# A change to a kernel

A Trainium2 kernel in raw Bass. Each change is traced through the code before it is run; then its result is given, and at the end why.

## The inputs

From the reference program:

~~~python
D_MODEL = 1024
BATCH = 1
SEQ = 512
DEPTH = 2
CHUNK = 64
Q_BLOCK = 128
EPS = 1e-6
MLA_HEADS = 6
MLA_Q_RANK = 256
MLA_KV_RANK = 128
MLA_NOPE = 64
MLA_ROPE = 32
MLA_V = 64
ROPE_THETA = 10000.0
DIFF_HEADS = 6
DIFF_QK = 32
DIFF_V = 2 * DIFF_QK
CH_HEADS = 4
CH_HD = 64
CH_LEFT = 8
CH_BAND = (CH_LEFT + 1) * CHUNK
REL_MAX = 256
N_REL = REL_MAX + CHUNK
MLA_WIDTH = MLA_HEADS * MLA_V
DIFF_WIDTH = DIFF_HEADS * DIFF_V
CH_WIDTH = CH_HEADS * CH_HD
MIX_WIDTH = MLA_WIDTH + DIFF_WIDTH + CH_WIDTH
IN_MLA = MLA_Q_RANK + MLA_KV_RANK + MLA_ROPE
IN_DIFF = 2 * DIFF_HEADS * 2 * DIFF_QK + DIFF_HEADS * DIFF_V
IN_CH = 3 * CH_WIDTH
IN_WIDTH = IN_MLA + IN_DIFF + IN_CH
D_FF = 2816
CONV_W = 3
DEPTH_2 = 1
N_HEADS_ATTN = 8
HEAD_DIM = 64
D_ATTN = N_HEADS_ATTN * HEAD_DIM
D_SSM = D_MODEL // 2
SSM_GROUP = 16
N_SSM_GROUPS = D_SSM // SSM_GROUP
SSM_STATE = 64
DT_MIN = 1e-3
DT_MAX = 1e-1
N_EXPERT_GROUPS = 4
EXPERTS_PER_GROUP = 8
TOP_K = 2
D_EXPERT = D_MODEL // 4
def setup_inputs(seed=0):
    out = dict(first_inputs(seed))
    for name, value in second_inputs(seed + 1).items():
        if name != "x":
            out[name + "_2"] = value
    return out
def setup_inputs(seed=0):
    import zlib
    import numpy as np
    out = dict(_drawn_inputs(seed))
    spreads = {}
    factors = {'mla_q_norm': 3.001,
     'mla_kv_norm': 2.957,
     'diff_norm': 3.172,
     'mla_out_norm': 2.887,
     'chunk_out_norm': 4.49,
     'norm_mix_g_2': 2.827,
     'q_norm_g_2': 7.855,
     'k_norm_g_2': 5.667,
     'ssm_A_re_2': 64.0,
     'ssm_B_im_2': 2.765,
     'ssm_C_re_2': 2.673,
     'b_router_group_2': 29.057,
     'b_router_expert_2': 8.0,
     'ssm_C_im_2': 2.835,
     'norm_ffn_g_2': 3.905}
    for name, (base, spread) in spreads.items():
        noise = np.random.default_rng([zlib.crc32(name.encode()), seed]).standard_normal(out[name].shape)
        drawn = base * np.exp(spread * noise) if base else spread * noise
        out[name] = __import__('jax').numpy.asarray(drawn.astype(out[name].dtype))
    for name, factor in factors.items():
        out[name] = (out[name] * factor).astype(out[name].dtype)
    return out
~~~

## The kernel

This version passes the check below. Parts that the changes do not touch are left out, as marked.

~~~python
import math
from contextlib import ExitStack
import concourse.bass as bass
from concourse import mybir
F32 = mybir.dt.float32
F32R = mybir.dt.float32r
I32 = mybir.dt.int32
ALU = mybir.AluOpType
ACT = mybir.ActivationFunctionType
AX_X = mybir.AxisListType.X
P = 128
T = 512
D = 1024
KD = D // P
NQ = T // P
LAYERS = 2
# ... lines 17 to 24 left out
CH_SCALE = CH_HD ** -0.5
# ... lines 26 to 28 left out
SLOT = 2 * KD * P
# ... lines 30 to 55 left out
PAR = {}
# ... lines 57 to 63 left out
CON = {}
# ... lines 65 to 137 left out
FINAL, FFN2 = 2 * LAYERS, 2 * LAYERS + 1
X_PARTS = 4
def squares_at(i, k, part=0):
    return SQUARES_AT[i] + ((2 * k + part) if i == FINAL else k) + 1
def sums_at(i, k, part=0):
    return SUMS_AT[i] + ((2 * (k - 1) + part) if i == FINAL else k - 1) + 1
# ... lines 144 to 173 left out
EG, EPG = 4, 8
NE = EG * EPG
DE = D // 4
NR = EG + NE
# ... lines 178 to 187 left out
EXPERT_WORDS = KD * 2 * DE + 2 * D
CON2 = {}
_at = 0
for _name, _n in (("mix_norm", KD), ("ffn_norm", KD), ("q_gain", 1), ("k_gain", 1), ("b_forget", 1), ("d_skip", YT),
                  ("a_re", ST), ("a_im", ST), ("log_dt", ST), ("w_f", KD * FH), ("w_router", KD * NR), ("b_router", NR),
                  ("causal", P), ("before", P), ("place", 2 * NQ), ("base", NE), ("falling", NE), ("index", P), ("partition", 1), ("spare", 1), ("more_at", LISTS)):
    CON2[_name] = (_at, _at + _n)
# ... lines 195 to 210 left out
W2_SPLITS, H2_SPLITS = LAYERS * (BLOCKS_PROJ + BLOCKS_OUT + JF + BLOCKS_FFN_OUT), LAYERS * 3 * KD
# ... lines 212 to 214 left out
RING0 = LAYERS * LAYER_BLOCKS // RING * 16
assert LAYERS * LAYER_BLOCKS % RING == 0
# ... lines 217 to 227 left out
def second_outputs():
    out = [("norm2", 0), ("norm2", 1)]
# ... lines 230 to 237 left out
        out.append(MID_TILES[FIRST_QK + t])
        if t == 1:
            out += [("C", ST - 2), ("C", ST - 1), ("f", 0)]
        elif t >= 2:
            out.append(("qk_sum", t - 2))
    out += [("qk_sum", 6), ("glu", 0), ("qk_sum", 7)]
# ... lines 244 to 251 stand in the diff
PLACE2 = {name: n + 1 for n, name in enumerate(SECOND_OUT)}
SECOND0 = (LAYERS + 1) * PER_LAYER
def done2(*name):
    return SECOND0 + PLACE2[name]
def last_use2(n):
    if n == B2_U:
# ... lines 258 to 274 left out
assert TILE_OF_PAIR == tuple(k for lo, hi in OUT_NORM_TILES for k in range(lo, hi))
def build(nc, a, out):
    with ExitStack() as ctx:
# ... lines 278 to 292 left out
        con2 = sb("con2", [P, CON2_W])
# ... lines 294 to 369 left out
        def square_tiles(i, part=0):
            if i == FFN2:
                return late_square[:, 0:T], (late_square[:, T:2 * T], rstd[:, 0, :])
            if part:
                return rstd[:, 0, :], (sum_tiles[3], sum_tiles[4])
            return sum_tiles[0], (sum_tiles[1], sum_tiles[2])
# ... lines 376 to 405 left out
        for n in range(BLOCKS_OUT2):
            lo = (1 - n % 2) * SLOT
# ... lines 408 to 411 left out
        ht = [ring[tc // 2][:, tc % 2 * D:(tc % 2 + 1) * D] for tc in range(NQ)]
# ... lines 413 to 419 left out
        xgt = rstd.rearrange("p c t -> p (c t)")
# ... lines 421 to 427 left out
        rs = sb("rs", [P, 24, NQ])
        logits = sb("logits", [P, NQ, NR])
# ... lines 430 to 445 left out
        bank = [ctx.enter_context(nc.psum_tensor(f"bank{b}", [P, T], F32)) for b in range(8)]
        def c(name, n=None):
            lo, hi = CON[name]
            return con[:, lo:hi] if n is None else con[:, lo + n:lo + n + 1]
        def c2(name, n=None):
            lo, hi = CON2[name]
            return con2[:, lo:hi] if n is None else con2[:, lo + n:lo + n + 1]
        def g(name, n):
            lo = PAR[name][0]
            return par[:, lo + n:lo + n + 1]
        pe_done = sem("pe_done")
# ... lines 457 to 462 left out
        summed = sem("summed")
# ... lines 464 to 472 left out
        squares = sem("squares")
        logs = sem("logs")
        rstd_ready = sem("rstd_ready")
        normed = sem("normed")
# ... lines 477 to 527 left out
        qk_filled = sem("qk_filled")
# ... lines 529 to 555 left out
        x_added2 = sem("x_added2")
        r_step = sem("r_step")
# ... lines 558 to 560 left out
        block_expert = sem("block_expert")
        turned_out = sem("turned_out")
# ... lines 563 to 573 left out
        x_turned = sem("x_turned")
# ... lines 575 to 592 left out
        def _(sp):
# ... lines 594 to 605 left out
            for l in range(LAYERS):
# ... lines 607 to 611 left out
                if l == 0:
                    sp.dma_start(con2[:], a["con2"]).then_inc(con2_in, 16)
# ... lines 614 to 642 left out
            def load2(n, src):
                if n >= RING:
                    sp.wait_ge(pe_done, done2(*last_use2(n - RING)))
                else:
                    sp.wait_ge(pe_done, done(LAYERS - 1, *last_use(n - RING + LAYER_BLOCKS)))
                sp.dma_start(ring[n % RING][:], src).then_inc(arrived[n % RING], 16)
            load2(B2_U, a["w2_in"][0])
            sp.wait_ge(pe_done, done(LAYERS - 1, *last_use(B2_S - RING + LAYER_BLOCKS)))
# ... lines 651 to 665 left out
            def load_down(e):
                slot = e % FIXED_SLOTS
                sp.dma_start(expert_part(e, KD * 2 * DE, 2 * D), a["experts"][e, :, KD * 2 * DE:]).then_inc(expert_down_in[slot], 16)
# ... lines 669 to 680 left out
            sp.wait_ge(pe_done, done2("norm2", 2))
# ... lines 682 to 685 left out
            for n in range(SPARE):
# ... lines 687 to 692 left out
                sp.dma_start(expert_part(NE + n, KD * 2 * DE, 2 * D), a["experts"][e, :, KD * 2 * DE:]).then_inc(expert_down_in[slot], 16)
# ... lines 694 to 719 left out
        def _(pe):
            order = []
            def finish(ins, *name):
                order.append(name)
                return ins.then_inc(pe_done, 1)
# ... lines 725 to 727 left out
            def norm_sum(i, dst, *name, part=0):
                acc, pair = square_tiles(i, part)
                pe.wait_ge(summed, sums_at(i, KD - 2, part))
                pe.matmul(dst[:], c("ones"), acc, start=True, stop=False)
                pe.wait_ge(squares, squares_at(i, KD - 1, part))
                finish(pe.matmul(dst[:], c("ones"), pair[(KD - 1) % 2], start=False, stop=True), *name)
            pe.sem_inc(pe_done, PER_LAYER)
            pe.wait_ge(con_in, 16)
            for l in range(LAYERS):
                if l:
                    norm_sum(l * 2, bank[7], "norm", 0)
                else:
                    for k in range(KD):
                        pe.wait_ge(squares, squares_at(0, k))
# ... lines 742 to 773 left out
                def token_tile(b, tc):
# ... lines 775 to 777 left out
                    tok = slice(tc * P, (tc + 1) * P)
# ... lines 779 to 949 left out
            def mid_tile(i):
# ... lines 951 to 963 left out
                if name == "v":
                    for tc in range(2 * (i % 2), 2 * (i % 2) + 2):
                        part_, tok = dst[:, tc % 2 * 256:(tc % 2 + 1) * 256], slice(tc * P, (tc + 1) * P)
# ... lines 967 to 1040 left out
            for m in range(KD):
# ... lines 1042 to 1045 left out
                for k in range(YT):
                    if m == 0:
                        pe.wait_ge(h_split, SSM_SPLIT + k + 1)
                    ins = three2(bank[m % 2][:], n, slice((m % 4 * YT + k) * P, (m % 4 * YT + k + 1) * P),
                                 h_low[:, 4 + k, :], us_high[:, k, :], k == 0, k == YT - 1)
                finish(ins, "pssm", m)
            for name in attention2_order():
                step, n = name[0], name[1]
                if step == "scores2":
# ... lines 1055 to 1064 left out
                    finish(pe.matmul(s[:, 0:nk], qa[:, hd, i * P:(i + 1) * P], ka[:, hd, 0:nk], start=True, stop=True),
                           "scores2", n)
                elif step == "turn2":
# ... lines 1068 to 1071 left out
                    for kc in range(i + 1):
                        ins = pe.transpose(bank[3 + n % 2][:, kc * P:(kc + 1) * P], probs2[:, n % PBUF2, kc * P:(kc + 1) * P], c("ident"))
                    finish(ins, "turn2", n)
                else:
# ... lines 1076 to 1084 left out
                    finish(ins, "heads2", n, kc)
            for m in range(KD):
                n = B2_PATTN + m // 4
                pe.wait_ge(w_split, REST_SPLIT + m // 4 + 2)
                if m >= 2:
                    pe.wait_ge(mix_step, m - 1)
                for k in range(4):
                    if m == 0:
                        pe.wait_ge(h_split, ATTN_SPLIT + k + 1)
# ... lines 1094 to 1099 stand in the diff
                if m >= 2:
                    pe.wait_ge(x_added2, m - 1)
                for k in range(KD):
                    if m == 0:
                        pe.wait_ge(h_split, MIXED_SPLIT + k + 1)
# ... lines 1105 to 1125 stand in the diff
                ins = pe.matmul(bank[0][:, 0:NE], c("ones"), rt[:, 4, j, :], start=j == 0, stop=j == NQ - 1)
            finish(ins, "count", 0)
            for tc in range(NQ):
                for j in range(tc + 1):
                    ins = pe.matmul(bank[1][:, tc * NE:(tc + 1) * NE], c("ones") if j < tc else c2("before"), rt[:, 4, j, :],
                                    start=j == 0, stop=j == tc)
                finish(ins, "rank", tc)
            pe.wait_ge(chosen_at, 2)
            for n in range(2 * NQ):
                ins = pe.matmul(bank[2][:, 0:LISTS], chosen[:, n * P:(n + 1) * P],
                                chosen[:, 2 * NQ * P + n * LISTS:2 * NQ * P + (n + 1) * LISTS],
# ... lines 1137 to 1142 stand in the diff
            def x_turn(p):
                if isinstance(p, int):
                    pe.wait_ge(gathered[p % 2], p // 2 * 16 + 16)
                else:
                    pe.wait_ge(gathered_more, p * 16 - 16 * STEPS)
                rows = xg[p % 2 if isinstance(p, int) else 0]
                for hf in range(2):
                    if not (isinstance(p, int) and p == 0):
                        pe.wait_ge(x_turned, p * 2 + (hf - 1))
                    for k in range(4):
                        ins = pe.transpose(bank[hf][:, k * P:(k + 1) * P], rows[:, (4 * hf + k) * P:(4 * hf + k + 1) * P], c("ident"))
                    ins.then_inc(x_turn_done, 1)
            def gate_up(p, at=None):
                pe.wait_ge(x_turned, p * 2 + 2)
# ... lines 1157 to 1165 left out
                for k in range(KD):
                    if at is None:
                        for s in range(2):
                            ins = pe.matmul(bank[2][s * ROWS:(s + 1) * ROWS, :], xgt[:, k * P + s * ROWS:k * P + (s + 1) * ROWS],
                                            expert_part(2 * p + s, k * 2 * DE, 2 * DE), start=k == 0, stop=k == KD - 1)
                    else:
                        ins = pe.matmul(bank[2][:], xgt[:, k * P:(k + 1) * P], experts[:, bass.ds(at + k * 2 * DE, 2 * DE)],
                                        start=k == 0, stop=k == KD - 1)
                ins.then_inc(gated, 1)
            def h_turn(p):
                pe.wait_ge(hidden, p + 1)
                for k in range(2):
                    ins = pe.transpose(bank[4][:, k * P:(k + 1) * P], hh[:, 1, k * P:(k + 1) * P], c("ident"))
                ins.then_inc(h_turn_done, 1)
            def down(p, at=None):
# ... lines 1181 to 1190 left out
                for hf in range(2):
                    for k in range(2):
                        w = KD * 2 * DE + k * D + hf * T
                        if at is None:
                            for s in range(2):
                                ins = pe.matmul(bank[5 + hf][s * ROWS:(s + 1) * ROWS, :], hgt[:, k * P + s * ROWS:k * P + (s + 1) * ROWS],
# ... lines 1197 to 1234 left out
        def _(pool):
# ... lines 1236 to 1278 left out
            for l in range(LAYERS):
# ... lines 1280 to 1289 left out
                with pool.Fori(l * (ST // LAYERS), (l + 1) * (ST // LAYERS)) as st:
# ... lines 1291 to 1294 left out
            pool.wait_ge(pe_done, done(LAYERS - 1, "ffn_out", KD - 1))
# ... lines 1296 to 1311 left out
            pool.memset(qa[FD:P, :, :], 1.0).then_inc(qk_filled, 1)
            pool.memset(ka[FD:P, :, :], 0.0).then_inc(qk_filled, 1)
            pool.wait_ge(qk_filled, 2)
            pool.memset(ka[FD:FD + 1, :, :], 1.0).then_inc(qk_filled, 1)
            pool.wait_ge(qk_filled, 3)
            pool.wait_ge(f_step, 8)
            pool.dma_start(qa[FD:FD + 1, :, :], fg[3][0:FH, :]).then_inc(cum_in, 16)
            pool.dma_start(ka[FD + 1:FD + 2, :, :], fg[4][0:FH, :]).then_inc(cum_in, 16)
# ... lines 1320 to 1325 stand in the diff
            pool.wait_ge(pe_done, done2("w_out2", KD - 1))
            pool.memset(xg[0], 0.0).then_inc(spare_zero, 1)
            pool.wait_ge(spare_zero, 1)
            pool.dma_start(hrows_d[T:T + 1, :], xg[0][0:1, :]).then_inc(hrows_out, 16)
            for tc in range(NQ):
                pool.wait_ge(turned_out, 2 * (tc + 1))
                pool.dma_start(hrows_d[tc * P:(tc + 1) * P, :], ht[tc]).then_inc(hrows_out, 16)
# ... lines 1333 to 1369 left out
        def _(act):
            def root(i):
                act.activation(rstd[:, 0, :], bank[7][:], ACT.Ln, scale=1.0 / D, bias=c("eps")).then_inc(logs, 1)
                act.wait_ge(logs, i + 1)
                act.activation(rstd[:, 1, :], rstd[:, 0, :], ACT.Exp, scale=-0.5).then_inc(rstd_ready, 1)
            def square(i, k, part=0):
                acc, pair = square_tiles(i, part)
                if k >= 3:
                    act.wait_ge(summed, sums_at(i, k - 2, part))
                act.activation(pair[k % 2] if k else acc, x[:, k, :], ACT.Square, scale=c("final_norm", k) if part else 1.0)\
                   .then_inc(squares, 1)
            act.preload_act_table_set("natural_log_exp_and_others")
            act.wait_ge(con_in, 16)
            for k in range(KD):
                act.wait_ge(x_in[k * X_PARTS // KD], 16)
                act.activation(h[:, k, :], x[:, k, :], ACT.Square).then_inc(squares, 1)
            for l in range(LAYERS):
                def split_high(n, par_, words=SLOT):
                    act.wait_ge(w_lowered, n + (l * SPLITS + 1))
                    act.activation(w_high[par_][:, 0:words], w_part[par_][:, 0:words], ACT.Copy).then_inc(w_split, 1)
# ... lines 1390 to 1394 left out
                for k in range(KD):
                    act.wait_ge(h_lowered, l * (3 * KD) + (k + 1))
                    act.activation(h_high[:, k, :], h_part[:, k, :], ACT.Copy).then_inc(h_split, 1)
                act.wait_ge(lam_step, l * 5 + 2)
                act.activation(lam[:, 2:4], lam[:, 0:2], ACT.Exp).then_inc(lam_exp, 1)
                if l == 0:
                    act.wait_ge(con2_in, 16)
                    act.activation(s5[:, 15, :], c2("log_dt"), ACT.Exp).then_inc(s5_act, 1)
                for t in range(14):
                    if l == 0 and t == 3:
                        act.wait_ge(s5_step, 2)
                        act.activation(s5r, s5a[:, 0, :], ACT.Exp).then_inc(s5_act, 1)
# ... lines 1407 to 1412 left out
                    if t < 3:
                        act.activation(cqkv[:, t, :], bank[t % 4][:], ACT.Copy).then_inc(feature_out, 1)
                    elif t == 3:
                        act.wait_ge(roped, l * (MLA_H + 2) + 1)
                        act.activation(stat[:, 0, 0:1], c("eps"), ACT.Copy).then_inc(feature_out, 1)
# ... lines 1418 to 1420 left out
                    else:
                        scale = 1.0 if 7 <= t < 10 or t >= 12 else (c("diff_q", t - 4) if t < 7 else CH_SCALE)
                        dst = {4: 0, 5: 1, 6: 2, 7: 3, 8: 4, 9: 5, 10: 6, 11: 7, 12: 8, 13: 9}[t]
                        act.activation(qk[:, dst, :], bank[t % 4][:], ACT.Copy, scale=scale).then_inc(feature_out, 1)
                    if t % 2 and t < 13:
                        split_high((t + 3) // 2, (t + 3) // 2 % 2)
                def mla_roots():
                    act.wait_ge(pe_done, done(l, "sum_q", 0))
                    act.activation(tmp[2][:], bank[4][:], ACT.Ln, scale=1.0 / Q_RANK, bias=c("eps")).then_inc(mla_logs, 1)
                    act.wait_ge(pe_done, done(l, "sum_kv", 0))
                    act.activation(tmp[3][:], bank[3][:], ACT.Ln, scale=1.0 / KV_RANK, bias=c("eps")).then_inc(mla_logs, 1)
                    act.wait_ge(mla_logs, l * 2 + 2)
                    act.activation(tmp[2][:], tmp[2][:], ACT.Exp, scale=-0.5).then_inc(mla_rstd, 1)
                    act.activation(tmp[3][:], tmp[3][:], ACT.Exp, scale=-0.5).then_inc(mla_rstd, 1)
                def up_copy(name, n):
                    act.wait_ge(pe_done, done(l, name, n))
                    if name == "uq":
                        act.activation(qm[0:NOPE, n, :], bank[6][0:NOPE, :], ACT.Copy, scale=MLA_SCALE).then_inc(uq_out, 1)
                    else:
                        act.activation(km[0:NOPE, n, :], bank[6][0:NOPE, :], ACT.Copy).then_inc(uq_out, 1)
                def turn(t):
# ... lines 1442 to 1450 left out
                    act.activation(pt[pair % 2 * 2 + hd % 2][:, 0:i + 1, i * P:(i + 1) * P],
                                   bank[3 + t % 2][:, 0:(i + 1) * P].rearrange("p (c q) -> p c q", q=P),
                                   ACT.Copy).then_inc(turned, 1)
                copied = 0
                for u, (kind, hd, m, i) in enumerate(MAPS):
# ... lines 1456 to 1460 left out
                    act.activation(probs[u % PBUF][:, 0:nk], probs[u % PBUF][:, 0:nk], ACT.Exp, bias=stat[:, 0, u:u + 1],
                                   scale=-1.0, accum_out=rsum[:, u:u + 1]).then_inc(exped, 1)
# ... lines 1463 to 1483 left out
                for n, (lo, hi) in enumerate(OUT_NORM_TILES):
                    act.wait_ge(pe_done, done(l, "out_norm", n))
                    width = 64 if hi == lo + 1 else (hi - lo) * P
                    act.activation(orst[n][:], bank[n][:], ACT.Ln, scale=1.0 / width, bias=c("eps")).then_inc(out_logs, 1)
                for n in range(5):
                    act.wait_ge(out_logs, l * 5 + (n + 1))
                    act.activation(orst[n][:], orst[n][:], ACT.Exp, scale=-0.5).then_inc(out_rstd, 1)
                split_high(BLOCKS_PROJ + 1, 1)
                for p, k in enumerate(TILE_ORDER[1]):
                    act.wait_ge(h_lowered, l * (3 * KD) + (KD + p + 1))
                    act.activation(h_high[:, k, :], h_part[:, k, :], ACT.Copy).then_inc(h_split, 1)
# ... lines 1495 to 1503 left out
                def conv_tap(j, par_, ready, free):
                    for s in range(2):
# ... lines 1506 to 1508 left out
                        act.activation(conv[2 * par_ + s], bank[2 * par_ + s][:], ACT.Identity,
                                       scale=conv_g(2, s, j), bias=conv_g(3, s, j)).then_inc(conv_base, 1)
# ... lines 1511 to 1513 left out
                def conv_g(tap, s, j):
                    lo = PAR["conv_w"][0] + tap * 2 * JF + s * JF
# ... lines 1516 to 1519 left out
                for k in range(KD):
                    act.wait_ge(h_lowered, l * (3 * KD) + (2 * KD + k + 1))
                    act.activation(h_high[:, k, :], h_part[:, k, :], ACT.Copy).then_inc(h_split, 1)
# ... lines 1523 to 1533 left out
                def act_high_parts(lo, hi):
                    for n in range(lo, hi):
                        act.wait_ge(act_lowered, l * JF + (n + 1))
                        act.activation(act_high[n], act_part[n], ACT.Copy).then_inc(act_split, 1)
# ... lines 1538 to 1571 left out
            act.activation(bmat.rearrange("p a c n -> p (a c n)"), ring[B2_S % RING][:, 0:2 * ST * SPC], ACT.Copy).then_inc(b_copied, 1)
            act.wait_ge(w_lowered, F_SPLIT)
            act.activation(wf_split[:, 0, :], wf_part[:, 0, :], ACT.Copy).then_inc(w_split, 1)
            act.wait_ge(pe_done, done2("norm2", 0))
            act.activation(sum_tiles[0], bank[7][:], ACT.Ln, scale=1.0 / D, bias=c("eps")).then_inc(final_log, 1)
            act.wait_ge(final_log, 1)
            act.activation(sum_tiles[1], sum_tiles[0], ACT.Exp, scale=-1.0).then_inc(final_act, 1)
            act.activation(rstd[:, 1, :], sum_tiles[0], ACT.Exp, scale=-0.5).then_inc(final_act, 1)
            act.wait_ge(final_step, 1)
            act.activation(sum_tiles[1], sum_tiles[2], ACT.Ln, scale=1.0 / D, bias=c("eps")).then_inc(final_log, 1)
            act.wait_ge(final_log, 2)
            act.activation(sum_tiles[3], sum_tiles[1], ACT.Exp, scale=-0.5).then_inc(final_act, 1)
            def mid_weights(b):
                act.wait_ge(w_lowered, MID_SPLIT + b)
                act.activation(mid_high[b % 2][:], mid_part[b % 2], ACT.Copy).then_inc(w_split, 1)
            def gelu_sigmoid(a_):
                act.wait_ge(y_step, YSTEPS * a_ + YSTEPS)
                act.activation(y5[1], y5[1], ACT.Sigmoid, scale=2.0 * math.sqrt(2.0 / math.pi)).then_inc(y_sig, 1)
            def u_copy(t):
                act.wait_ge(pe_done, done2("u", t))
                act.activation(us[:, t, :], bank[t % 2][:], ACT.Copy).then_inc(u_out, 1)
            for k in range(KD):
                act.wait_ge(h_lowered, H2_SPLITS + k + 1)
                act.activation(h2_high[:, k, :], h2_part[:, k, :], ACT.Copy).then_inc(h_split, 1)
# ... lines 1596 to 1599 left out
            for i in range(FIRST_QK):
# ... lines 1601 to 1608 left out
                else:
                    act.wait_ge(pe_done, done2(*MID_TILES[i]))
                    act.activation(va[:, 2 * half[0]:2 * half[0] + 2, n * 256:(n + 1) * 256],
                                   bank[i % 2][:].rearrange("p (c v) -> p c v", c=2), ACT.Copy).then_inc(g_out, 1)
# ... lines 1613 to 1616 left out
            def qk_copy(t):
                act.wait_ge(pe_done, done2(*MID_TILES[FIRST_QK + t]))
                act.activation(qk_place[:, t, :], bank[(0, 1, 6, 7)[t % 4]][:], ACT.Copy).then_inc(qk_raw, 1)
# ... lines 1620 to 1631 left out
            def qk_root(t):
                act.wait_ge(pe_done, done2("qk_sum", t))
                act.activation(qk_scale[:, t, :], bank[4 + t % 2][:], ACT.Ln, scale=1.0 / FD, bias=c("eps")).then_inc(qk_log, 1)
                act.wait_ge(qk_log, t + 1)
                act.activation(qk_scale[:, t, :], qk_scale[:, t, :], ACT.Exp, scale=-0.5).then_inc(qk_rst, 1)
            act.wait_ge(pe_done, done2("f", 0))
            act.activation(fg[0][0:FH, :], bank[4][0:FH, :], ACT.Identity, bias=c2("b_forget")[0:FH, :]).then_inc(f_out, 1)
            for t in range(2, 8):
# ... lines 1640 to 1643 left out
                if t == 2:
                    act.wait_ge(f_step, 2)
                    act.activation(fg[2][0:FH, :], fg[1][0:FH, :], ACT.Exp, scale=-1.0).then_inc(f_step, 1)
                    act.wait_ge(f_step, 3)
                    act.activation(fg[2][0:FH, :], fg[2][0:FH, :], ACT.Ln, bias=c("ones")[0:FH, 0:1]).then_inc(f_step, 1)
# ... lines 1649 to 1652 left out
            def weight_high2(n):
                act.wait_ge(w_lowered, REST_SPLIT + n)
                act.activation(high2[n][:], part2[n][:], ACT.Copy).then_inc(w_split, 1)
            def tile_high2(at, high, part_):
                act.wait_ge(h_lowered, at)
                act.activation(high, part_, ACT.Copy).then_inc(h_split, 1)
# ... lines 1659 to 1669 left out
            def turn2(t):
# ... lines 1671 to 1676 left out
                act.activation(ptb[hd % 4][:, 0:i + 1, i * P:(i + 1) * P],
                               bank[3 + t % 2][:, 0:(i + 1) * P].rearrange("p (c q) -> p c q", q=P), ACT.Copy).then_inc(turned2, 1)
            for u in range(FH * NQ):
                nk = (u % NQ + 1) * P
                act.wait_ge(maxed2, u + 1)
                act.activation(probs2[:, u % PBUF2, 0:nk], probs2[:, u % PBUF2, 0:nk], ACT.Exp, bias=stat[:, 0, u:u + 1],
                               scale=-1.0, accum_out=rsum[:, u:u + 1]).then_inc(exped2, 1)
# ... lines 1684 to 1710 left out
            act.wait_ge(pe_done, done2("pattn", KD - 1))
            early_expert(0)
            weight_high2(5)
            for k in range(KD):
                act.wait_ge(x_added2, k + 1)
                square(FFN2, k)
# ... lines 1717 to 1726 stand in the diff
            def act_x_turn(p):
                for hf in range(2):
# ... lines 1729 to 1735 stand in the diff
            act_x_turn(0)
            for p in range(STEPS):
                act_silu(p)
                act_x_turn(p + 1)
            act.wait_ge(planned, 1)
            more = act.value_load(steps_i[0:1, 0:1], min_val=0, max_val=MAX_MORE - 1) + 1
# ... lines 1742 to 1746 left out
        def _(dve):
# ... lines 1748 to 1752 left out
            def normalise(i, dst, gain):
                dve.wait_ge(rstd_ready, i + 1)
                for k in range(KD):
                    dve.scalar_tensor_tensor(dst[:, k, :], x[:, k, :], gain(k), rstd[:, 1, :], ALU.mult, ALU.mult)\
                       .then_inc(normed, 1)
            def add_square(i, k, part=0):
                acc, pair = square_tiles(i, part)
                dve.wait_ge(squares, squares_at(i, k, part))
                if k >= 2:
                    dve.wait_ge(summed, sums_at(i, k - 1, part))
                dve.tensor_tensor(acc, acc, pair[k % 2], ALU.add).then_inc(summed, 1)
# ... lines 1764 to 1775 left out
            def s5_angles():
                dve.wait_ge(s5_act, 1)
                th, thc = s5ang[:, 0, :], s5ang[:, 1, :]
                s5_do(dve.tensor_tensor(th, c2("a_im"), s5[:, 15, :], ALU.mult))
                s5_do(dve.tensor_tensor(s5a[:, 0, :], c2("a_re"), s5[:, 15, :], ALU.mult))
# ... lines 1781 to 1832 left out
            for l in range(LAYERS):
# ... lines 1834 to 1851 left out
                def normalise_and_split(norm, i, gain):
                    dve.wait_ge(rstd_ready, l * 2 + (norm + 1))
                    for k in range(KD + 1):
                        if k < KD:
                            dve.scalar_tensor_tensor(h[:, k, :], x[:, k, :], gain(k), rstd[:, 1, :], ALU.mult, ALU.mult)\
                               .then_inc(normed, 1)
                        if k:
                            dve.wait_ge(normed, l * (2 * KD) + (norm * KD + k))
# ... lines 1860 to 1865 left out
                lo = PAR["lam"][0]
# ... lines 1867 to 1876 left out
                lo = PAR["diff_norm"][0]
                dve.tensor_scalar(gdiff[:], par[:, lo:lo + 3], g("one_minus_lam_init", 0), None, ALU.mult).then_inc(lam_step, 1)
# ... lines 1879 to 1937 left out
                def biased_minimum(u):
# ... lines 1939 to 1943 left out
                    if u == 0 and l:
                        dve.wait_ge(powers_out, l * (ST // LAYERS) * 16)
# ... lines 1946 to 2025 left out
                def conv_g(tap, s, j):
                    lo = PAR["conv_w"][0] + tap * 2 * JF + s * JF
# ... lines 2028 to 2121 left out
            dve.tensor_scalar(s5[:, 16, 0:1], c2("q_gain"), FD ** -0.5, None, ALU.mult).then_inc(r_step, 1)
            dve.wait_ge(r_step, 1)
# ... lines 2124 to 2143 left out
            dve.wait_ge(pe_done, done2("norm2", 1))
# ... lines 2145 to 2148 left out
            for k in range(KD + 1):
                if k < KD:
                    dve.scalar_tensor_tensor(h[:, k, :], x[:, k, :], both_gains[:, k:k + 1], rstd[:, 0, :], ALU.mult, ALU.mult)\
                       .then_inc(normed, 1)
                if k:
                    dve.wait_ge(normed, 2 * LAYERS * KD + k)
# ... lines 2155 to 2259 left out
            for u in range(FH * NQ):
                nk = (u % NQ + 1) * P
                dve.wait_ge(pe_done, done2("scores2", u))
                if u == 0:
                    dve.wait_ge(mask_made, 2 * LAYERS + 2)
# ... lines 2265 to 2304 left out
            for m_ in range(KD):
                dve.scalar_tensor_tensor(x[:, m_, :], x[:, m_, :], c("final_norm", m_), rstd[:, 1, :], ALU.mult, ALU.mult)\
                   .then_inc(normed, 1)
                dve.wait_ge(normed, (2 * LAYERS + 1) * KD + m_ + 1)
                dve.wait_ge(pe_done, done2("w_out2", m_))
                dve.tensor_tensor(x[:, m_, :], x[:, m_, :], bank[2 + m_ % 2][:], ALU.add).then_inc(x_added2, 1)
                if m_ in (1, 3):
                    mask_weights2(6 + m_ // 2)
# ... lines 2313 to 2319 stand in the diff
                ins.then_inc(r_step, 1)
                dve.wait_ge(r_step, made[0])
            def wide(v, w):
                return v.rearrange("p (c o) -> p c o", o=1).to_broadcast([P, NQ, w])
            falling = c2("falling").rearrange("p (o e) -> p o e", o=1).to_broadcast([P, NQ, NE])
            def first_equal(hot, values, best, w):
                r_do(dve.tensor_tensor(hot, values, wide(best, w), ALU.is_equal))
# ... lines 2327 to 2336 stand in the diff
            r_do(dve.tensor_reduce(rs[:, 0, :], lg, AX_X, ALU.max))
            ghot = rt[:, 0, :, 0:EG]
            first_equal(ghot, lg, rs[:, 0, :], EG)
            r_do(dve.tensor_scalar(ghot, ghot, BIG, -BIG, ALU.mult, ALU.add))
            le = rt[:, 1, :, :]
            r_do(dve.tensor_tensor(le.rearrange("p c (g e) -> p c g e", g=EG),
                                   logits[:, :, EG:NR].rearrange("p c (g e) -> p c g e", g=EG),
                                   ghot.rearrange("p c (g o) -> p c g o", o=1).to_broadcast([P, NQ, EG, EPG]), ALU.add))
            hot1, hot2, le2 = rt[:, 2, :, :], rt[:, 3, :, :], rt[:, 6, :, :]
            r_do(dve.tensor_reduce(rs[:, 1, :], le, AX_X, ALU.max))
            first_equal(hot1, le, rs[:, 1, :], NE)
            r_do(dve.scalar_tensor_tensor(le2, hot1, -3 * BIG, le, ALU.mult, ALU.add))
            r_do(dve.tensor_reduce(rs[:, 2, :], le2, AX_X, ALU.max))
            first_equal(hot2, le2, rs[:, 2, :], NE)
            dve.tensor_tensor(rt[:, 4, :, :], hot1, hot2, ALU.add).then_inc(ranked, 1)
            r_do(dve.tensor_tensor(ge, lg, wide(rs[:, 0, :], EG), ALU.subtract))
            r_do(dve.tensor_tensor(rs[:, 3, :], rs[:, 2, :], rs[:, 1, :], ALU.subtract))
            assert made[0] == R_EXP, made[0]
            dve.wait_ge(pe_done, done2("count", 0))
            base = c2("base").rearrange("p (o e) -> p o e", o=1).to_broadcast([P, NQ, NE])
# ... lines 2357 to 2364 left out
            r_do(dve.tensor_tensor(ends[:, 4, :], ends[:, 4, :], c2("base"), ALU.subtract))
# ... lines 2366 to 2382 left out
            rows = c2("index").rearrange("p (o r) -> p o r", o=1).to_broadcast([P, 2 * NQ, P])
            columns = c2("index")[:, 0:LISTS].rearrange("p (o r) -> p o r", o=1).to_broadcast([P, 2 * NQ, LISTS])
# ... lines 2385 to 2390 left out
            dve.tensor_tensor(in_pair, in_pair, each(c2("place"), LISTS), ALU.mult).then_inc(chosen_at, 1)
            r_do(dve.tensor_scalar(ends[:, 5, :], ends[:, 3, :], c2("partition"), None, ALU.is_le))
# ... lines 2393 to 2395 left out
            r_do(dve.tensor_copy(more_i[:, 1, :], c2("more_at")[0:1, :]))
            dve.wait_ge(pe_done, done2("lists", 0))
            r_do(dve.tensor_scalar(pad[:], bank[2][:, 0:LISTS], 0.0, c2("spare"), ALU.is_equal, ALU.mult))
# ... lines 2399 to 2403 left out
            r_do(dve.tensor_reduce(rs[:, 5, :], ge, AX_X, ALU.add))
            r_do(dve.tensor_scalar(rs[:, 6, :], rs[:, 4, :], 1.0, None, ALU.add))
            r_do(dve.tensor_tensor(rs[:, 5, :], rs[:, 5, :], rs[:, 6, :], ALU.mult))
            r_do(dve.reciprocal(rs[:, 7, :], rs[:, 5, :]))
            r_do(dve.tensor_tensor(rs[:, 8, :], rs[:, 7, :], rs[:, 4, :], ALU.mult))
# ... lines 2409 to 2414 left out
            def dve_y(p):
                for hf in range(2):
                    dve.wait_ge(down_done, p * 2 + (hf + 1))
# ... lines 2418 to 2424 left out
                    dve.tensor_copy(dst[:, hf * T:(hf + 1) * T], bank[5 + hf][:]).then_inc(y_evac, 1)
# ... lines 2426 to 2435 left out
            for tc in range(NQ):
                dve.wait_ge(rows_in[tc], 16)
                for hf in range(2):
                    n = 2 * tc + hf
                    half = slice(hf * T, (hf + 1) * T)
                    dve.wait_ge(x_back, n + 1)
                    dve.scalar_tensor_tensor(result[:, tc, half], rows_at[:, 2 * tc, half], rs[:, 7, tc:tc + 1], bank[BACK[n]][:],
                                             ALU.mult, ALU.add).then_inc(comb_step, 1)
                    dve.wait_ge(comb_step, n + 1)
# ... lines 2445 to 2450 stand in the diff
YSTEPS = 4
S5_ANGLE = 11
S5_STEPS = 28
R_EXP = 1 + 4 + 1 + 4 + 1 + 1 + 1 + 4 + 1 + 1 + 4 + 2
def layout(inputs):
    import numpy as np
    f = np.float32
# ... lines 2458 to 2464 left out
    L = LAYERS
# ... lines 2466 to 2473 left out
    put("ident", np.eye(P, dtype=f))
    put("ones", 1)
    put("block64", np.kron(np.eye(2, dtype=f), np.ones((64, 64), f)))
# ... lines 2477 to 2482 left out
    sign = np.ones((P, 1), f)
    sign[96:96 + half] = -1
    put("sign", sign)
    put("eps", EPS)
# ... lines 2487 to 2495 left out
    for name, src in (("attn_norm", "attn_norm"), ("ffn_norm", "ffn_norm"), ("q_norm", "mla_q_norm"), ("kv_norm", "mla_kv_norm"),
# ... lines 2497 to 2537 left out
    con2 = np.zeros((P, CON2_W), f)
# ... lines 2539 to 2552 left out
    put2("w_router", tiles(np.concatenate([two("w_router_group"), two("w_router_expert")], 1), NR))
# ... lines 2554 to 2605 left out
~~~

## The check

Each version is built for the chip and then run in the instruction-level simulator with its race detector on. The run must end, and the outputs must be finite and agree with the reference within bounds. A version can fail by a data race, a semaphore race, a deadlock, NaN or inf, wrong values, a read of memory that it has not written, or a refusal by the build. The simulator fills memory that was never written with NaN and refuses most reads of bytes that still belong to an earlier tile.

## Change 1, to the kernel above

~~~diff
--- before.py
+++ after.py
@@ -244,8 +244,8 @@
     out += [("glu", m) for m in range(1, YT)] + [("pssm", m) for m in range(KD)]
     out += attention2_order()
     out += [("pattn", m) for m in range(KD)] + [("w_out2", m) for m in range(KD)]
-    out += [("norm2", 2)]
-    out += [("router", c) for c in range(NQ)] + [("ht", n) for n in range(2 * NQ)]
+    out += [("router", c) for c in range(NQ)] + [("norm2", 2)]
+    out += [("ht", n) for n in range(2 * NQ)]
     out += [("count", 0)] + [("rank", c) for c in range(NQ)] + [("lists", 0), ("experts", 0)]
     return out
 SECOND_OUT = second_outputs()
@@ -1094,6 +1094,16 @@
                     ins = three2(bank[m % 2][:], n, slice((m % 4 * 4 + k) * P, (m % 4 * 4 + k + 1) * P),
                                  attn_high[:, k, :], h_low[:, k, :], k == 0, k == 3)
                 finish(ins, "pattn", m)
+            def router(k):
+                pe.wait_ge(x_added2, k + 1)
+                if k == 0:
+                    pe.wait_ge(qk_filled, 3 + KD)
+                for tc in range(NQ):
+                    ins = pe.matmul(bank[ROUTER_BANKS[tc]][:, 0:NR], x[:, k, tc * P:(tc + 1) * P],
+                                    con2[:, CON2["w_router"][0] + k * NR:CON2["w_router"][0] + (k + 1) * NR],
+                                    start=k == 0, stop=k == KD - 1)
+                    if k == KD - 1:
+                        finish(ins, "router", tc)
             for m in range(KD):
                 n = B2_OUT + m // 2
                 pe.wait_ge(w_split, REST_SPLIT + m // 2 + 4)
@@ -1105,21 +1115,23 @@
                     ins = three2(bank[2 + m % 2][:], n, slice((k * 2 + m % 2) * P, (k * 2 + m % 2 + 1) * P),
                                  mixed_both[:, KD + k, :], mixed_both[:, k, :], k == 0, k == KD - 1)
                 finish(ins, "w_out2", m)
-            norm_sum(FFN2, bank[7], "norm2", 2)
-            for k in range(KD):
-                pe.wait_ge(normed, (2 * LAYERS + 2) * KD + k + 1)
-                for tc in range(NQ):
-                    ins = pe.matmul(bank[tc][:, 0:NR], h[:, k, tc * P:(tc + 1) * P],
-                                    con2[:, CON2["w_router"][0] + k * NR:CON2["w_router"][0] + (k + 1) * NR],
-                                    start=k == 0, stop=k == KD - 1)
-                    if k == KD - 1:
-                        finish(ins, "router", tc)
+                if m:
+                    router(m - 1)
+            router(KD - 1)
+            acc, last_squares = square_tiles(FFN2)
+            pe.wait_ge(summed, sums_at(FFN2, KD - 2))
+            pe.wait_ge(squares, squares_at(FFN2, KD - 1))
+            for tc in range(NQ):
+                dst, tok = bank[2][:, tc * NQ:(tc + 1) * NQ], slice(tc * P, (tc + 1) * P)
+                pe.matmul(dst, acc[:, tok], c("ones")[:, 0:NQ], start=True, stop=False)
+                ins = pe.matmul(dst, last_squares[(KD - 1) % 2][:, tok], c("ones")[:, 0:NQ], start=False, stop=True)
+            finish(ins, "norm2", 2)
             for n in range(2 * NQ):
-                if n >= 4:
-                    pe.wait_ge(turned_out, n - 3)
+                if n >= 3:
+                    pe.wait_ge(turned_out, n - 2)
                 for k in range(4):
                     f = 4 * (n % 2) + k
-                    ins = pe.transpose(bank[4 + n % 4][:, k * P:(k + 1) * P], h[:, f, n // 2 * P:(n // 2 + 1) * P], c("ident"))
+                    ins = pe.transpose(bank[3 + n % 3][:, k * P:(k + 1) * P], x[:, f, n // 2 * P:(n // 2 + 1) * P], c("ident"))
                 finish(ins, "ht", n)
             pe.wait_ge(ranked, 1)
             for j in range(NQ):
@@ -1137,6 +1149,7 @@
                                 start=n == 0, stop=n == 2 * NQ - 1)
             finish(ins, "lists", 0)
             pe.wait_ge(block_expert, 1)
+            pe.wait_ge(turned_out, 2 * NQ)
             finish(pe.matmul(bank[3][0:1, 0:LISTS], block_f[:, 0:1], con[:, CON["ident"][0]:CON["ident"][0] + LISTS],
                              start=True, stop=True), "experts", 0)
             assert order == SECOND_OUT
@@ -1320,6 +1333,9 @@
             pool.wait_ge(gelued, YT)
             pool.memset(causal_row[:, 0:T - P], 0.0).then_inc(mask_made, 1)
             pool.tensor_copy(causal_row[:, T - P:T], c2("causal")).then_inc(mask_made, 1)
+            for k in range(KD):
+                lo = CON2["w_router"][0] + k * NR
+                pool.tensor_scalar(con2[:, lo:lo + NR], con2[:, lo:lo + NR], c2("ffn_norm", k), None, ALU.mult).then_inc(qk_filled, 1)
             for m_ in range(KD):
                 pool.wait_ge(mix_step, m_ + 1)
                 pool.tensor_tensor(gates[:, m_, :], gates[:, m_, :], gates[:, KD + m_, :], ALU.add).then_inc(mixed, 1)
@@ -1717,10 +1733,15 @@
                 if k in (2, 4):
                     weight_high2(5 + k // 2)
             act.wait_ge(pe_done, done2("norm2", 2))
-            root(2 * LAYERS)
+            act.activation(rs[:, 20, :], bank[2][:, 0:NQ * NQ].rearrange("p (c o) -> p c o", o=NQ)[:, :, 0], ACT.Ln, scale=1.0 / D,
+                           bias=c("eps")).then_inc(logs, 1)
+            act.wait_ge(logs, 2 * LAYERS + 1)
+            act.activation(rs[:, 21, :], rs[:, 20, :], ACT.Exp, scale=-0.5).then_inc(rstd_ready, 1)
+            act.wait_ge(rstd_ready, 2 * LAYERS + 1)
             for n in range(2 * NQ):
                 act.wait_ge(pe_done, done2("ht", n))
-                act.activation(ht[n // 2][:, n % 2 * T:(n % 2 + 1) * T], bank[4 + n % 4][:], ACT.Copy).then_inc(turned_out, 1)
+                act.activation(ht[n // 2][:, n % 2 * T:(n % 2 + 1) * T], bank[3 + n % 3][:], ACT.Copy,
+                               scale=rs[:, 21, n // 2:n // 2 + 1]).then_inc(turned_out, 1)
             act.wait_ge(r_step, R_EXP)
             act.activation(rt[:, 5, :, 0:EG], rt[:, 5, :, 0:EG], ACT.Exp).then_inc(r_exp, 1)
             act.activation(rs[:, 4, :], rs[:, 3, :], ACT.Exp).then_inc(r_exp, 1)
@@ -1729,7 +1750,10 @@
                     act.wait_ge(x_turn_done, p * 2 + (hf + 1))
                     if not (isinstance(p, int) and p == 0):
                         act.wait_ge(gated, p)
-                    act.activation(xgt[:, hf * T:(hf + 1) * T], bank[hf][:], ACT.Copy).then_inc(x_turned, 1)
+                    for k in range(4):
+                        ins = act.activation(xgt[:, hf * T + k * P:hf * T + (k + 1) * P], bank[hf][:, k * P:(k + 1) * P], ACT.Copy,
+                                             scale=c2("ffn_norm", 4 * hf + k))
+                    ins.then_inc(x_turned, 1)
             def act_silu(p):
                 act.wait_ge(gated, p + 1)
                 act.activation(hh[:, 0, :], bank[2][:, 0:DE], ACT.Silu).then_inc(silu2, 1)
@@ -2313,7 +2337,6 @@
                     lower_weights2(6 + m_ // 2)
                 if m_ >= 2:
                     add_square(FFN2, m_ - 1)
-            normalise(2 * LAYERS, h, lambda k: c2("ffn_norm", k))
             made[0] = 1
             def r_do(ins):
                 made[0] += 1
@@ -2327,10 +2350,12 @@
                 r_do(dve.tensor_tensor(hot, hot, falling[:, :, 0:w], ALU.mult))
                 r_do(dve.tensor_reduce(rs[:, 23, :], hot, AX_X, ALU.max))
                 r_do(dve.tensor_tensor(hot, falling[:, :, 0:w], wide(rs[:, 23, :], w), ALU.is_equal))
+            dve.wait_ge(rstd_ready, 2 * LAYERS + 1)
             for tc in range(NQ):
                 dve.wait_ge(pe_done, done2("router", tc))
                 made[0] += 1
-                dve.tensor_tensor(logits[:, tc, :], bank[tc][:, 0:NR], c2("b_router"), ALU.add).then_inc(r_step, 1)
+                dve.scalar_tensor_tensor(logits[:, tc, :], bank[ROUTER_BANKS[tc]][:, 0:NR], rs[:, 21, tc:tc + 1], c2("b_router"),
+                                         ALU.mult, ALU.add).then_inc(r_step, 1)
             dve.wait_ge(r_step, made[0])
             lg = logits[:, :, 0:EG]
             ge = rt[:, 5, :, 0:EG]
@@ -2445,6 +2470,7 @@
                     dve.scalar_tensor_tensor(result[:, tc, half], rows_at[:, 2 * tc + 1, half], rs[:, 8, tc:tc + 1], result[:, tc, half],
                                              ALU.mult, ALU.add).then_inc(final_out, 1)
 HEAD_EVAC = VALUE_LAG + PAIR + NQ
+ROUTER_BANKS = (0, 1, 6, 7)
 GELU_AT = [7, 13, 19]
 HEAD_EVAC2 = VALUE_LAG2 + PAIR + NQ
 PATTN_SPLIT = 6
~~~

### Trace

1. Hunks in order.
 - `second_outputs`: the four `router` names move ahead of `("norm2", 2)`.
 - PE `router(k)`: banks `ROUTER_BANKS`, reads `x` and con2's w_router columns, waits on `x_added2` and `qk_filled`.
 - PE after each w_out2: `router(m - 1)`. Then norm2 goes into bank 2, and ht transposes `x` into banks 3, 4, 5.
 - PE before `experts`: `turned_out` >= 8.
 - Pool: scales w_router in place, eight increments of `qk_filled`.
 - ACT: rs rows 20 and 21 replace `root`; ht copies take a scale; x_turn copies are split in four with the ffn_norm scale.
 - DVE: `normalise(2 * LAYERS, h, ...)` goes; logits use `rs[:, 21, tc:tc + 1]`.
 - `ROUTER_BANKS = (0, 1, 6, 7)`, a global defined at module level and looked up when build runs.

2. Name order. PE finishes w_out2 0..7. The interleaved `router(0..6)` finish nothing, because `if k == KD - 1` guards it. `router(7)` finishes router 0..3, then norm2 2, then ht. That equals the new list, so `assert order == SECOND_OUT` holds and every done2 value names the right instruction. SP's `done2("norm2", 2)` now also implies the router matmuls, a later and therefore safe point.

3. Does the interleaving deadlock? `router(0)` follows w_out2 1 and needs x_added2 >= 1, which needs w_out2 0, already issued. At m=4, w_out2 4 follows w_out2 3 and `router(2)`, which needs x_added2 >= 3, i.e. DVE m_=2. In DVE, `add_square(FFN2, 1)` at the end of m_=2 needs the square of k=1, which ACT makes after x_added2 >= 2. ACT does `weight_high2(6)` at k=2, after x_added2 >= 3, and its lowered half comes from DVE at m_=1. PE's w_split wait for m=4 is thus served after w_out2 2. At m=6, `weight_high2(7)` at k=4 needs x_added2 >= 5, from w_out2 4, which is behind PE by then. Last trip: `router(7)` needs x_added2 8 from w_out2 7. No cycle.

4. Are the router banks free? pattn m writes bank m%2; its last readers are the steps behind mix_step 7 and 8. w_out2 0 waits `h_split, MIXED_SPLIT + k + 1` for all eight k; those tiles come after Pool's `mixed`, whose loop does `pool.wait_ge(mix_step, m_ + 1)`. So banks 0 and 1 are drained before `router(0)`. Banks 6 and 7 served earlier qk tiles (`(0, 1, 6, 7)[t % 4]`), copied by `qk_copy` before the attention could run. Other evacuation lines for those banks are left out; pattn's waits on all four ATTN_SPLIT tiles stand behind the attention outputs.

5. Four open accumulation groups: does any start flag clear another's bits? By the Trainium skill's PSUM page, `first_mm` clears the whole 2 KiB bank over the written quadrants. The router groups sit in four separate banks, and w_out2 alternates in banks 2 and 3. No group shares a bank with another open one.

6. norm2 places four groups in bank 2, columns 0-3, 4-7, 8-11, 12-15, each started and stopped before the next. A later start clears bits only and the data stay, by the same page; group tc is already complete. Bank 2's earlier user, w_out2 6, is read by x_added2 7, and `router(7)` waited for 8. Operands: `acc[:, tok]` is [128,128] stationary, ones [128,4] moving, output [128,4]. Shapes agree; token tc*128+p lands on partition p. `last_squares[1]` is `rstd[:, 0, :]`, the tile square k=7 fills, and acc holds squares 0..6 after summed `sums_at(FFN2, 6)`. The old sum is reproduced, transposed.

7. Reading it: ACT waits norm2, takes column 0 of each four into `rs[:, 20, :]`, [P,4] to [P,4]. `logs` is waited at 2*LAYERS+1 = 5, as `root(4)` did, and `rstd_ready` reaches 5. ACT itself waits on 5 before using `rs[:, 21, ...]` as a scale, which closes the stale-scalar hazard. DVE waits on 5 too. Other rs rows printed are 0 to 8 and 23.

8. w_router scaled in place: who fills it and who may read it half done? The con2 DMA precedes `act.wait_ge(con2_in, 16)` in layer 0, long before `gelued`, on which Pool waits. Pool then makes eight ops on disjoint 36-column spans, with an SBUF pointer scalar. qk_filled: two memsets give 2, waited; the third gives 3, waited; then 8 more give 11 = 3 + KD. PE's wait of 11 needs every one, and any earlier wait of 3 cannot be met by the new ops. No PSUM operand is on Pool.

9. Are the values equal? Old logits: sum of x·g·rstd·w. New: (sum of x·(g·w))·rstd + b_router, with `ALU.mult, ALU.add` in scalar_tensor_tensor. Equal up to fp32 rounding. `made[0]` goes 1 to 5 as before, so R_EXP still matches.

10. The rows sent out are xᵀ·rstd, without the gain. x_turn transposes a gathered row's chunk 4*hf+k, putting features on partitions, and the copy applies `c2("ffn_norm", 4 * hf + k)`. The chunk index agrees: PE transposes `rows[:, (4 * hf + k) * P:...]`. hf=0 covers 0..3, hf=1 covers 4..7. Zero spare rows stay zero.

11. x_turned now follows only the fourth copy. Could PE read xgt or overwrite bank hf too early? The Trainium skill's PSUM page calls ScalarE's queue strict FIFO, and the ScalarE page describes one element pipeline; the four copies are the same kind of operation, so the last completion follows the earlier ones on that account. The skill gives no explicit completion-order statement for ACT; this stays a small risk. Counts stay one per half, so `p * 2 + 2` holds.

12. ht banks: n uses 3+n%3. n=3 waits turned_out 1 (n=0 drained), n=5 waits 3, n=7 (bank 4) waits 5 (n=4 drained). Bank 3 at n=0 was w_out2 7's, read before x_added2 8. The last user of bank 3 is n=6, turned_out 7; `experts` waits 8 before writing bank 3. Later h_turn (bank 4) and down (bank 5) follow that wait on PE.

13. Later users of the router banks: count in bank 0 and rank in bank 1 follow `ranked`, which DVE raises after reading all four logits banks. lists in bank 2 waits chosen_at 2, raised by DVE after rstd_ready 5, thus after ACT's read. DVE on 0, 1, 6, 7 beside PE on 3..5 and ACT on 2..5 shares no bank without a semaphore.

14. xgt aliases rstd. x_turn copies come after `x_turn_done`, which PE raises long after its norm2 read; DVE's reads of `rstd[:, 1, :]` end before x_added2 8. The removed normalise took its `normed` increments with it; the PE wait on `(2 * LAYERS + 2) * KD` went in the same diff, and the remaining printed waits ask for at most (2*LAYERS+2)*KD, reached earlier by DVE.

15. Weighing: no printed line yields a failure. The riskiest new access is the in-place w_router write by Pool, closed by `pe.wait_ge(qk_filled, 3 + KD)`; next is bank 3 reuse, closed by `pe.wait_ge(turned_out, 2 * NQ)`. Residual doubt lies in x_turned covering four copies. The forecast is that the version passes.

Verdict before the run: it passes the check (chance of passing: 86 in 100).

### Result

The version passed the check. It also gave the right result on a Trainium2 chip.

## Why change 1 passed

A near version failed with a data race:

~~~text
PsumBankConflict: PSUM bank conflict (core 0): PE WRITE(bank3) and the earlier Activation READ(bank3) both use PSUM bank 3, partitions 0-31, and nothing orders them: the earlier instruction is Activation instruction #1006 and engine PE is only synchronized with Activation instructions through #1004.
Prior Instruction I-13092 : ACT Activation wait:S[pe_done]>=1120 out=[dt.float32@ring1_set+1024:[[2048, 128], [1, 512]]] in=[dt.float32@bank3_set:[[512, 128], [1, 512]], 0, dt.float32@rs_set+87:[[96, 128], [1, 1]], 0] func=ActivationFunctionType.Copy  update:S[turned_out]++1
[cut]
~~~

From that version to this one:

~~~diff
--- before.py
+++ after.py
@@ -1150,4 +1150,5 @@
             finish(ins, "lists", 0)
             pe.wait_ge(block_expert, 1)
+            pe.wait_ge(turned_out, 2 * NQ)
             finish(pe.matmul(bank[3][0:1, 0:LISTS], block_f[:, 0:1], con[:, CON["ident"][0]:CON["ident"][0] + LISTS],
                              start=True, stop=True), "experts", 0)
~~~

The easiest place to break is the new ht bank cycle, `bank[3 + n % 3]`. Eight ht steps of four transposes each over banks 3, 4 and 5 put n=0, 3 and 6 in bank 3, and the `experts` matmul writes `bank[3][0:1, 0:LISTS]` soon after. The loop's last wait, at n=7, asks for `turned_out` >= 5, which covers copies n=0 to 4 only. The waits between it and `experts` (`ranked`, `chosen_at`, `block_expert`) are on other semaphores. `pe.wait_ge(turned_out, 2 * NQ)` asks for all eight copies, n=6 included.

The near version lacks only that line. In its message, the reader's scale is `rs_set+87`, row 21 and column 3 (21*4+3), and its output starts at `ring1_set+1024`: this is copy n=6. PE is ordered only through #1004, which is n=4, two copies before #1006.

Before the change ht used banks 4 to 7. Bank 3's last user before `experts` was router tile 3, which DVE read before raising `ranked`.

The deciding rule is in the message and the PSUM skill page: two engines must not touch one bank and quadrant unordered. The failure there is the checker's; the near version's chip behaviour is not run, while this version gave the right result on the chip.

The trace in hindsight. Right, and by the real cause: step 12 decided it, giving bank 3's last ht as n=6, seventh on `turned_out`, with `experts` waiting for 8. The near message confirms that count. Step 4 rested partly on left-out evacuation lines for banks 6 and 7, and step 11 on FIFO order for four copies under one increment. The pass settles those for the check, and the chip run gave the right result. The trace never asked whether a left-out alias overwrites `x`, which the ht transposes now read in place of `h`; the pass shows no such fault.

To carry over. When a transpose loop is moved to fewer or different PSUM banks, find the last user of each bank and check that the next writer is ordered after that reader (here by its count), not just behind the loop's own lagged wait.
